# A change to a kernel

A Trainium2 kernel in Tile for eight cores. Each change is traced through the code before it is run; then its result is given, and at the end why.

## The inputs

From the reference program:

~~~python
D_MODEL = 1024
BATCH = 1
SEQ = 512
DEPTH = 1
MLA_HEADS = 8
MLA_Q_LORA = 256
MLA_KV_LORA = 256
MLA_NOPE = 64
MLA_ROPE = 32
MLA_V = 64
ROPE_THETA = 10000.0
DIL_PAIRS = ((128, 1), (512, 4), (2048, 16))
DIL_GROUPS = 3
DIL_HEADS_PER_GROUP = 4
DIL_HEAD_DIM = 128
DIL_HEADS = DIL_GROUPS * DIL_HEADS_PER_GROUP
MEM_LEN = 256
MEM_HEADS = 4
MEM_HEAD_DIM = 128
D_FF = 2816
N_BRANCHES = 3
Q_BLOCK = 128
EPS = 1e-5
ALPHA = (2 * DEPTH) ** 0.25
BETA = (8 * DEPTH) ** -0.25
MLA_OUT = MLA_HEADS * MLA_V
DIL_OUT = DIL_HEADS_PER_GROUP * DIL_HEAD_DIM
DIL_QKV = 3 * DIL_HEADS * DIL_HEAD_DIM
MEM_OUT = MEM_HEADS * MEM_HEAD_DIM
GATE_COLS = N_BRANCHES * D_MODEL
IN_SPLITS = (MLA_Q_LORA, MLA_KV_LORA, MLA_ROPE, DIL_QKV, MEM_OUT, GATE_COLS)
IN_COLS = MLA_Q_LORA + MLA_KV_LORA + MLA_ROPE + DIL_QKV + MEM_OUT + GATE_COLS
kernel_name = "hybrid_gated_mla_dilated_mem_encoder"
_first_inputs = setup_float32
_narrow_inputs = setup_float32
~~~

The reference program's inputs, by name, type and shape, before any split over the cores:

~~~text
x: bfloat16 [1, 512, 1024]
mem: bfloat16 [1, 256, 1024]
w_in: bfloat16 [1, 1024, 8736]
mla_q_norm: bfloat16 [1, 256]
mla_kv_norm: bfloat16 [1, 256]
w_uq: bfloat16 [1, 256, 768]
w_ukv: bfloat16 [1, 256, 1024]
w_mem_kv: bfloat16 [1, 1024, 1024]
w_br_mla: bfloat16 [1, 512, 1024]
w_br_dil: bfloat16 [1, 512, 1024]
w_br_mem: bfloat16 [1, 512, 1024]
w_o: bfloat16 [1, 1024, 1024]
ffn1_w_gate: bfloat16 [1, 1024, 2816]
ffn1_w_up: bfloat16 [1, 1024, 2816]
ffn1_w_down: bfloat16 [1, 2816, 1024]
ffn2_w_gate: bfloat16 [1, 1024, 2816]
ffn2_w_up: bfloat16 [1, 1024, 2816]
ffn2_w_down: bfloat16 [1, 2816, 1024]
ln1_g: bfloat16 [1, 1024]
ln1_b: bfloat16 [1, 1024]
ln2_g: bfloat16 [1, 1024]
ln2_b: bfloat16 [1, 1024]
ln3_g: bfloat16 [1, 1024]
ln3_b: bfloat16 [1, 1024]
~~~

## The kernel

This version passes the check below. Parts that the changes do not touch are left out, as marked.

~~~python
import contextlib
import numpy as np
import ml_dtypes
import concourse.bass as bass
from concourse import mybir
BF = mybir.dt.bfloat16
F32 = mybir.dt.float32
I32 = mybir.dt.int32
AF = mybir.ActivationFunctionType
OP = mybir.AluOpType
AX = mybir.AxisListType
GROUPS = [list(range(8))]
ALPHA = 2.0 ** 0.25
# ... lines 14 to 59 left out
def kernel(tc, ins, outs):
    nc = tc.nc
    V, S, G, PE, SP = nc.vector, nc.scalar, nc.gpsimd, nc.tensor, nc.sync
# ... lines 63 to 74 left out
    with contextlib.ExitStack() as es:
        W = es.enter_context(tc.sbuf_pool(name="wts", bufs=1))
        A = es.enter_context(tc.sbuf_pool(name="acts", bufs=1))
        T = es.enter_context(tc.sbuf_pool(name="tmp", bufs=2))
        P = es.enter_context(tc.psum_pool(name="ps", bufs=1))
        es.enter_context(tc.manual_schedule())
        def mmp(shape=(128, 512), dt=F32, name="mm"):
            return P.tile(list(shape), dt, name=name, tag="mm", bufs=4)
        def accp(shape=(128, 512), dt=F32, name="acc"):
            return P.tile(list(shape), dt, name=name, tag="acc", bufs=2)
        def tpp(shape=(128, 1024), dt=BF, name="tp"):
            return P.tile(list(shape), dt, name=name, tag="tp", bufs=1)
        def stp(shape=(128, 512), dt=F32, name="st"):
            return P.tile(list(shape), dt, name=name, tag="st", bufs=1)
        def mm(o, lhsT, rhs, start, stop, **k):
            return PE.matmul(o, lhsT=lhsT, rhs=rhs, start=start, stop=stop, **k)
        def evac(eng, o, i, scale=None):
            if eng == "V":
                if scale is None:
                    return V.tensor_copy(o, i)
                return V.tensor_scalar(out=o, in0=i, scalar1=scale, scalar2=None, op0=OP.mult)
            if scale is None:
                return S.copy(o, i)
            return S.activation(o, i, AF.Copy, scale=scale)
        wsrc = W.tile([128, 512], BF, name="wsrc")
        V.memset(wsrc[:], 1.0)
        epst = W.tile([128, 1], F32, name="epst")
        V.memset(epst[:], EPS)
        def preload(func):
            d = T.tile([128, 1], F32, name="preload")
            S.activation(d[:], epst[:], func)
        def warm(n, cols=512):
            ps = mmp(name="warm")
            for i in range(n):
                mm(ps[:, :cols], wsrc[:, 0:128], wsrc[:, :cols], True, True)
        hold = []
        def load(o, i, **k):
            d = SP.dma_start(out=o, in_=i, **k)
            while hold:
                tc.add_manual_dep(d.ins, hold.pop().ins.name, SYNC)
            return d
        kp = "(k p) f -> p k f"
        x_nat = W.tile([128, 4, 1024], BF, name="x_nat", tag="xw")
        xv = ins["x"][0].rearrange("(t p) d -> p t d", p=128)
        wg1 = W.tile([128, 8, 352], BF, name="wg1", tag="wg")
# ... lines 120 to 127 stand in the diff
        load(x_nat[:, 2:4, :], xv[:, 2:4, :])
        pid = SP.partition_id()
        head = pid // 2
        half = pid % 2
        pid_v = V.partition_id()
        half_v = pid_v % 2
        srcs_v = (pid_v // 2) % 2
        def load_down(i):
            wd = W.tile([128, 3, 1024], BF, name=f"wd{i}", tag="wd")
            src = ins[f"ffn{i}_w_down"][0]
            load(wd[:, 0:2, :], src[0:256, :].rearrange("(m p) d -> p m d", p=128))
            load(wd[0:96, 2, :], src[256:352, :])
            return wd
        wd1 = load_down(1)
        load(cst[:, 1:4, :], consts_d[:, 1:4, :])
        xo_nat = A.tile([64, 1024], BF, name="xo_nat")
        load(xo_nat[:], ins["x"][0].rearrange("(j r) d -> r j d", r=8)[bass.ds(pid, 1), :, :])
        eyea = W.tile([128, 128], F32, name="eyea")
        load(eyea[:], eyea_d[:])
        lnt = W.tile([128, 6, 8], BF, name="lnt")
        ln_nat = W.tile([48, 128], BF, name="ln_nat")
        for i in range(3):
            for k, nm in enumerate("gb"):
                load(ln_nat[16 * i + 8 * k:16 * i + 8 * k + 8, :], ins[f"ln{i + 1}_{nm}"][0].rearrange("(k p) -> k p", k=8))
        win = ins["w_in"][0].rearrange("(k p) c -> p k c", k=8)
        wdil = W.tile([128, 8, 9, 128], BF, name="wdil", tag="dw")
        dilv = win[:, :, 544:5152].rearrange("p k (g h c) -> p k g h c", g=9, h=4)
# ... lines 155 to 167 stand in the diff
        g_all = A.tile([128, 8, 3, 2, 32], BF, name="g_all")
        m_in = A.tile([128, 8, 64], BF, name="m_in")
# ... lines 170 to 179 stand in the diff
            inc = cc.remote_dma_broadcast_einops(o, i, remote_sem=sem, **kw)
            cc.wait_inc(sem, inc, acquire=[o if acquire is None else acquire])
        xT = W.tile([128, 8, 2, 8, 32], BF, name="xT", tag="xtw")
        def transpose_x(t):
            for h in range(2):
                tp = P.tile([128, 4, 16, 8], BF, name="tpx", tag="mm", bufs=4)
                for d in range(4):
# ... lines 187 to 198 stand in the diff
                        for dt in range(d0, d0 + 4):
# ... lines 200 to 208 stand in the diff
                k = 128 if m < 2 else 96
                ps = f.ps[m]
# ... lines 211 to 255 stand in the diff
                V.tensor_tensor(out=t1[:], in0=f.y, in1=bc(mu), op=OP.subtract)
                V.tensor_tensor(out=t1[:], in0=t1[:], in1=gb(0), op=OP.mult)
                V.reciprocal(rstd[:], rstd[:])
                V.tensor_tensor(out=t1[:], in0=t1[:], in1=bc(rstd[:]), op=OP.mult)
                r = V.tensor_tensor(out=outv, in0=t1[:], in1=gb(1), op=OP.add)
                f.t1, f.b = t1, gb(1)
# ... lines 262 to 274 stand in the diff
        transpose_x(2)
        transpose_x(3)
        rsA = fA.down("VSVS")
        tp = tpp((128, 8, 64))
        for dt in range(8):
            PE.transpose(tp[:, dt, :], xo_nat[:, 128 * dt:128 * dt + 128], ident[0:64, 0:64])
        V.tensor_copy(xoT[:], tp[:])
# ... lines 282 to 309 stand in the diff
        load(wc[:, 4:8, 0:544], win[:, 4:8, 0:544])
        cng = W.tile([128, 4], BF, name="cng")
        load(cng[:, 0:2], ins["mla_q_norm"][0].rearrange("(k p) -> p k", p=128), allow_slow_non_contiguous=True)
        load(cng[:, 2:4], ins["mla_kv_norm"][0].rearrange("(k p) -> p k", p=128), allow_slow_non_contiguous=True)
        kcs = W.tile([128, 64], F32, name="kcs")
# ... lines 315 to 320 stand in the diff
        qT = A.tile([128, 4, 2, 2, 2, 32], BF, name="qT")
        kT = A.tile([128, 2, 2, 2, 2, 32], BF, name="kT")
        kv0T = A.tile([128, 2, 2, 256], BF, name="kv0T")
        v0 = A.tile([128, 4, 128], BF, name="v0")
        v12 = A.tile([128, 2, 2, 128], BF, name="v12")
        def select(hf):
            hv = h1all[:, hf].rearrange("p (u s b) d j -> p u s b d j", u=2, s=2)
            for u in range(2):
                V.tensor_copy(h1sel[:, :, :, hf, u, :], hv[:, u, bass.ds(half_v, 1), :, :, :].rearrange("p s b d j -> p (s b) d j"))
        def proj_kv0(hf, eng):
            pk = mmp((128, 2, 256))
            for k in range(2):
                for dt in range(8):
                    mm(pk[:, k, :], wdil[:, dt, 3 + 3 * k, :], h1all[:, hf, :, dt, :], dt == 0, dt == 7)
            evac(eng, kv0T[:, :, hf, :], pk[:])
        def proj_q(hf, pq, q):
            for dt in range(8):
                mm(pq[:, q, :], wdil[:, dt, q, :] if q < 3 else wmq[:, dt, :], h1sel[:, :, dt, hf].rearrange("p b u j -> p b (u j)"), dt == 0, dt == 7)
        def evac_q(hf, pq, eng):
            evac(eng, qT[:, :, :, hf].rearrange("p q b u j -> p q b (u j)"), pq[:].rearrange("p q (b f) -> p q b f", b=2), scale=128.0 ** -0.5)
        def proj_k(hf, eng):
            pk = mmp((128, 2, 128))
            for g in range(2):
                for dt in range(8):
                    mm(pk[:, g, :], wdil[:, dt, 4 + g, :], h1sel[:, :, dt, hf].rearrange("p b u j -> p b (u j)"), dt == 0, dt == 7)
            evac(eng, kT[:, :, :, hf].rearrange("p q b u j -> p q b (u j)"), pk[:].rearrange("p q (b f) -> p q b f", b=2))
        def proj_gate(hf, b):
            pg = mmp((128, 8, 32))
            for dt in range(8):
                mm(pg[:], wgt[:, dt, 128 * b:128 * b + 128], h1all[:, hf, :, dt, :], dt == 0, dt == 7)
# ... lines 351 to 357 stand in the diff
        proj_q(0, pq, 1)
        lnB.stats()
        h1B = lnB.finish(h1own[:, 1])
        proj_q(0, pq, 2)
        proj_q(0, pq, 3)
# ... lines 363 to 369 stand in the diff
        pc = stp((128, 5, 64))
        for t in range(5):
            k = 128 if t < 4 else 64
            o = pc[:, t, :] if t < 4 else pc[64:128, t, :]
            for dt in range(8):
                mm(o, wc[:, dt, 128 * t:128 * t + k], h1own[:, :, dt, :], dt == 0, dt == 7)
        c32 = A.tile([128, 4, 64], F32, name="c32")
        csq = A.tile([128, 4, 64], BF, name="csq")
        S.activation(csq[:], pc[:, 0:4, :], AF.Square)
        kt = A.tile([128, 64], F32, name="kt")
        V.tensor_tensor(out=kt[64:128, :], in0=pc[64:128, 4, :], in1=kcs[64:128, :], op=OP.mult)
        V.tensor_tensor(out=c32[:], in0=pc[:, 0:4, :], in1=cng[:].unsqueeze(2).to_broadcast([128, 4, 64]), op=OP.mult)
        ga = [proj_gate(0, 0)]
        pst = stp((128, 3, 64))
        for q in range(2):
            for t in range(2):
                mm(pst[:, q, :], ones_c, csq[:, 2 * q + t, :], t == 0, t == 1)
        mm(pst[64:128, 2, :], lm[64:128, :], kt[64:128, :], True, True)
        crs = A.tile([128, 128], F32, name="crs")
        S.activation(crs[:].rearrange("p (q j) -> p q j", q=2), pst[:, 0:2, :], AF.Sqrt, bias=epst[:])
        S.copy(c_own[64:128, 4, :], pst[64:128, 2, :])
        V.reciprocal(crs[:], crs[:])
        for q in range(2):
            cd = V.tensor_tensor(out=c_own[:, 2 * q:2 * q + 2, :], in0=c32[:, 2 * q:2 * q + 2, :],
                                 in1=crs[:, 64 * q:64 * q + 64].unsqueeze(1).to_broadcast([128, 2, 64]), op=OP.mult)
        xchg(c_all[:], c_own[:], repeat="R p t j -> S p R t j")
        hold.append(h1B)
        wuq = W.tile([128, 2, 128], BF, name="wuq")
        load(wuq[:, :, 0:96], ins["w_uq"][0].rearrange("(k p) c -> p k c", p=128))
        wukv = W.tile([128, 2, 128], BF, name="wukv")
# ... lines 400 to 423 stand in the diff
            g()
        select(1)
        proj_kv0(1, "S")
        pq = mmp((128, 4, 128))
        for q in range(4):
            proj_q(1, pq, q)
        evac_q(1, pq, "V")
        proj_k(1, "V")
        tp = tpp((128, 4, 128))
        for k in range(4):
            PE.transpose(tp[:, k, :], kv0T[:, 1, k // 2, 128 * (k % 2):128 * (k % 2) + 128], ident)
        evac("V", v0[:], tp[:])
        G.tensor_copy(wuq[:, :, 96:112], wuq[:, :, 80:96])
        G.tensor_copy(wuq[:, :, 112:128], wuq[:, :, 64:80])
        qx = A.tile([128, 512], F32, name="qx")
        kx = A.tile([128, 512], F32, name="kx")
        vx = A.tile([128, 4, 2, 64], BF, name="vx")
        ps = mmp()
        for k in range(2):
            mm(ps[:], wuq[:, k, :], c_all[:, :, k, :], k == 0, k == 1)
        V.tensor_tensor(out=qx[:], in0=ps[:], in1=tqs[:], op=OP.mult)
        ps = mmp()
        for k in range(2):
            mm(ps[0:64, :], wukv[:, k, 0:64], c_all[:, :, 2 + k, :], k == 0, k == 1)
        S.copy(kx[0:64, :], ps[0:64, :])
        V.tensor_copy(kx[64:128, :].rearrange("p (r j) -> p r j", r=8), c_all[64:128, :, 4, :])
        ps = mmp((128, 4, 64))
        for t in range(4):
            for e in range(2):
                for k in range(2):
                    mm(ps[64 * e:64 * e + 64, t, :], c_all[:, 2 * t + e, 2 + k, :], wukv[:, k, 64:128], k == 0, k == 1)
        V.tensor_copy(vx[:, :, 0, :], ps[:])
        S.copy(vx[:, :, 1, :], ps[:])
# ... lines 457 to 463 stand in the diff
            def s1(f):
                f.ps = mmp()
                mm(f.ps[:], qx[:, 128 * f.t:128 * f.t + 128], kx[:], True, True)
            def s2(f):
                nm = T.tile([128, 1], F32, name="nm")
                V.tensor_reduce(out=nm[:], in_=f.ps[:], axis=AX.X, op=OP.max, negate=True)
                f.pr = T.tile([128, 512], BF, name="pr", bufs=3)
                f.den = T.tile([128, 1], F32, name="den", bufs=3)
                S.activation(f.pr[:], f.ps[:], AF.Exp, bias=nm[:], accum_out=f.den[:])
            def s4(f):
                rd = T.tile([128, 1], F32, name="rd")
                V.reciprocal(rd[:], f.den[:])
                V.tensor_scalar(out=f.pr[:], in0=f.pr[:], scalar1=rd[:], scalar2=None, op0=OP.mult)
            def s5(f):
                tp = tpx((128, 4, 128))
                for k in range(4):
                    PE.transpose(tp[:, k, :], f.pr[:, 128 * k:128 * k + 128], ident)
                f.pT = T.tile([128, 4, 128], BF, name="pT")
                evac("S", f.pT[:], tp[:])
            def s7(f):
# ... lines 484 to 491 stand in the diff
                f.b = b
            def s1(f):
                b = f.b
                f.ps0, f.ps1 = mmp(), mmp()
                q = lambda g: qT[:, g, b].rearrange("p h u j -> p (h u j)")
                mm(f.ps0[:], q(0), kv0T[:, 0].rearrange("p h f -> p (h f)"), True, True)
                for g in range(2):
                    mm(f.ps1[:, 128 * g:128 * g + 128], q(1 + g), kT[:, g, b].rearrange("p h u j -> p (h u j)"), True, True)
                mm(f.ps1[:, 256:512], q(3), kmT[:], True, True)
            def s2(f):
                b = f.b
                sb = T.tile([128, 768], F32, name="sb", bufs=1)
                mx = T.tile([128, 4], F32, name="mx")
                nx = T.tile([128, 2], F32, name="nx")
                V.tensor_tensor_reduce(out=sb[:, 0:512], in0=f.ps0[:], in1=bias[:, b, 0:512], scale=1.0, scalar=-3.0e38, op0=OP.add, op1=OP.max, accum_out=mx[:, 0:1])
                V.tensor_tensor_reduce(out=sb[:, 512:768], in0=f.ps1[:, 0:256], in1=bias[:, b, 512:768], scale=1.0, scalar=mx[:, 0:1], op0=OP.add, op1=OP.max, accum_out=mx[:, 1:2])
                V.tensor_reduce(out=nx[:, 1:2], in_=f.ps1[:, 256:512], axis=AX.X, op=OP.max, negate=True)
                V.tensor_scalar(out=nx[:, 0:1], in0=mx[:, 1:2], scalar1=-1.0, scalar2=None, op0=OP.mult)
                f.pr = T.tile([128, 1024], BF, name="prd")
# ... lines 511 to 513 left out
            def s4(f):
                rd = T.tile([128, 2], F32, name="rdd")
                V.reciprocal(rd[:], f.den[:])
                V.tensor_scalar(out=f.pr[:, 0:768], in0=f.pr[:, 0:768], scalar1=rd[:, 0:1], scalar2=None, op0=OP.mult)
                V.tensor_scalar(out=f.pr[:, 768:1024], in0=f.pr[:, 768:1024], scalar1=rd[:, 1:2], scalar2=None, op0=OP.mult)
            def s5(f):
                tp = tpx((128, 8, 128))
                for k in range(8):
                    PE.transpose(tp[:, k, :], f.pr[:, 128 * k:128 * k + 128], ident)
                f.pT = T.tile([128, 8, 128], BF, name="pTd")
                evac("V", f.pT[:], tp[:])
            def s7(f):
                b = f.b
                po = accp((128, 2, 2, 2, 32))
                for k in range(6):
                    mm(po[:, 0], v0[:, k, :] if k < 4 else v12[:, b, k - 4, :], f.pT[:, k, :], k == 0, k == 5)
                for k in range(2):
                    mm(po[:, 1], vm[:, k, :], f.pT[:, 6 + k, :], k == 0, k == 1)
                av = a_in[:].rearrange("p (u s b) (x j) -> p u s b x j", u=2, s=2, x=4)
                for s in range(2):
# ... lines 534 to 543 stand in the diff
                for dt in range(8):
                    mm(pv[:].rearrange("p g c -> p (g c)"), h1sel[:, b, dt].rearrange("p h u j -> p (h u j)"), wdil[:, dt, 7:9, :], dt == 0, dt == 7)
                evac("V", v12[:, b], pv[:])
# ... lines 547 to 558 stand in the diff
                mm(ps[:, 0:256], wmem[:, dt, 0, :], memT[:, dt, :], dt == 0, dt == 7)
            for mt in range(2):
                for dt in range(8):
                    mm(ps[:, 256 + 128 * mt:384 + 128 * mt], memT[:, dt, 128 * mt:128 * mt + 128], wmem[:, dt, 1, :], dt == 0, dt == 7)
            evac("V", kmT[:], ps[:, 0:256])
            evac("S", vm[:], ps[:, 256:512].rearrange("p (m c) -> p m c", m=2))
        tpi = [0]
        def tpx(shape):
# ... lines 567 to 573 stand in the diff
                if i < n:
                    its[i].s1()
                    its[i].s2()
                if 0 <= i - lags[0] < n:
                    its[i - lags[0]].s4()
                if i in fills:
                    fills[i]()
                if 0 <= i - lags[1] < n:
# ... lines 582 to 589 stand in the diff
        load(wg2[:], ins["ffn2_w_gate"][0].rearrange(kp, k=8))
# ... lines 591 to 690 stand in the diff
~~~

## The check

Each version is built for the chip and then run in the instruction-level simulator with its race detector on. The run must end, and the outputs must be finite and agree with the reference within bounds. A version can fail by a data race, a semaphore race, a deadlock, NaN or inf, wrong values, a read of memory that it has not written, or a refusal by the build. The simulator fills memory that was never written with NaN and refuses most reads of bytes that still belong to an earlier tile. Tile gives a tile its slot at its first write; tiles of one tag take their slots in the order in which the code first writes them, while other ready work may be reordered; a deadlock over slots is found when the kernel is built.

## Change 1, to the kernel above

~~~diff
--- before.py
+++ after.py
@@ -120,8 +120,9 @@
         wu1 = W.tile([128, 8, 352], BF, name="wu1", tag="wu")
         cst = W.tile([128, 4, 128], BF, name="cst")
         ident, ident4, ones_d, ones_c = (cst[:, i, :] for i in range(4))
-        load(x_nat[:, 0:2, :], xv[:, 0:2, :])
         load(cst[:, 0, :], consts_d[:, 0, :])
+        load(x_nat[:, 0, :], xv[:, 0, :])
+        load(x_nat[:, 1, :], xv[:, 1, :])
         for k in range(2):
             load(wg1[:, 4 * k:4 * k + 4, :], ins["ffn1_w_gate"][0].rearrange(kp, k=8)[:, 4 * k:4 * k + 4, :])
         load(wu1[:], ins["ffn1_w_up"][0].rearrange(kp, k=8))
@@ -155,13 +156,17 @@
         def load_dil(*gs):
             for g in gs:
                 load(wdil[:, :, g, :], dilv[:, :, g, bass.ds(head, 1), :])
-        load_dil(3, 6)
+        load_dil(3, 6, 0)
         rs_in = [A.tile([128, 8, 8, 32], BF, name=f"rsin{h}") for h in range(2)]
         rs_out = [A.tile([128, 8, 8, 32], BF, name=f"rsout{h}") for h in range(2)]
         h1own = A.tile([128, 2, 8, 32], BF, name="h1own")
         h1all = A.tile([128, 2, 8, 8, 32], BF, name="h1all")
-        h2own = A.tile([128, 2, 8, 32], BF, name="h2own")
-        h2all = h1all
+        CH = ((0, 16), (16, 48), (48, 64))
+        h2own = [A.tile([128, 8, b - a], BF, name=f"h2own{a}") for a, b in CH]
+        h1flat = h1all[:].rearrange("p h r d j -> p (h r d j)")
+        h2all = [h1flat[:, 64 * a:64 * b].rearrange("p (r d j) -> p r d j", r=8, d=8) for a, b in CH]
+        rin2 = [rs_in[i][:].rearrange("p s d j -> p (s d j)")[:, 0:64 * (b - a)].rearrange("p (s d j) -> p s d j", s=8, d=8) for i, (a, b) in zip((0, 1, 0), CH)]
+        rout2 = [rs_out[i][:].rearrange("p s d j -> p (s d j)")[:, 0:64 * (b - a)].rearrange("p (s d j) -> p s d j", s=8, d=8) for i, (a, b) in zip((0, 1, 0), CH)]
         c_own = A.tile([128, 5, 64], BF, name="c_own")
         c_all = A.tile([128, 8, 5, 64], BF, name="c_all")
         g_in = A.tile([128, 8, 3, 2, 32], BF, name="g_in")
@@ -170,10 +175,13 @@
         m_all = A.tile([128, 8, 64], BF, name="m_all")
         a_in = A.tile([128, 8, 128], BF, name="a_in")
         a_all = A.tile([128, 8, 128], BF, name="a_all")
-        f_in = [A.tile([128, 256], BF, name=f"f_in{h}") for h in range(2)]
-        f_all = [h1all[:, h].rearrange("p r d j -> p r (d j)") for h in range(2)]
+        f_in = [A.tile([4 * (b - a), 256], BF, name=f"f_in{a}") for a, b in CH]
+        f_all = [c_all[0:64].rearrange("p r t j -> p (r t j)")[:, 0:2048].rearrange("p (r f) -> p r f", r=8),
+                 h1flat[:, 0:2048].rearrange("p (r f) -> p r f", r=8),
+                 h1flat[0:64, 2048:4096].rearrange("p (r f) -> p r f", r=8)]
+        opad = A.tile([128, 8, 112], BF, name="opad")
         shared = [t[:] for t in rs_out] + [h1all[:], c_all[:], g_all[:], m_all[:], a_all[:]]
-        cc = es.enter_context(tc.collective(replica_groups=GROUPS, shared_outs=shared, sems=14))
+        cc = es.enter_context(tc.collective(replica_groups=GROUPS, shared_outs=shared, sems=17))
         sems = list(cc.sems)
         def xchg(o, i, acquire=None, **kw):
             sem = sems.pop(0)
@@ -187,12 +195,12 @@
                     PE.transpose(tp[:, d], x_nat[:, t, 128 * (4 * h + d):128 * (4 * h + d) + 128], ident)
                 evac("VS"[h], xT[:, 4 * h:4 * h + 4, t // 2, :, 16 * (t % 2):16 * (t % 2) + 16].rearrange("p d r j -> p d j r"), tp[:])
         class Ffn:
-            def __init__(f, i, hf, rhs, wg, wu, wd):
-                f.i, f.hf, f.rhs, f.w, f.wd = i, hf, rhs, (wg, wu), wd
-                f.hT = T.tile([128, 3, 256], BF, name="hT")
-                f.ps, f.vv = [], []
+            def __init__(f, n, rhs, wg, wu, wd, rin, rout):
+                f.n, f.rhs, f.w, f.wd, f.rin, f.rout = n, rhs, (wg, wu), wd, rin, rout
+                f.hT = T.tile([128, 3, 8 * n], BF, name="hT")
+                f.vv = []
             def gates(f):
-                f.ps = [mmp((128, 2, 256)) for _ in range(3)]
+                f.ps = [mmp((128, 2, 8 * f.n)) for _ in range(3)]
                 for d0 in (0, 4):
                     for m in range(3):
                         k = 128 if m < 2 else 96
@@ -200,9 +208,9 @@
                             mm(f.ps[m][:k, 0, :], f.w[0][:, dt, 128 * m:128 * m + k], f.rhs(dt), dt == 0, dt == 7)
                 for m in range(3):
                     k = 128 if m < 2 else 96
-                    th = T.tile([128, 256], F32, name="th")
+                    th = T.tile([128, 8 * f.n], F32, name="th")
                     S.activation(th[:k], f.ps[m][:k, 0, :], AF.Tanh, scale=0.5)
-                    vv = T.tile([128, 256], F32, name="vv", bufs=3)
+                    vv = T.tile([128, 8 * f.n], F32, name="vv", bufs=3)
                     V.scalar_tensor_tensor(out=vv[:k], in0=th[:k], scalar=1.0, in1=f.ps[m][:k, 0, :], op0=OP.add, op1=OP.mult)
                     f.vv.append(vv)
             def up(f, m):
@@ -211,45 +219,55 @@
                 for dt in range(8):
                     mm(ps[:k, 1, :], f.w[1][:, dt, 128 * m:128 * m + k], f.rhs(dt), dt == 0, dt == 7)
                 V.tensor_tensor(out=f.hT[:k, m, :], in0=f.vv[m][:k], in1=ps[:k, 1, :], op=OP.mult)
-            def down(f, engs="SVSV"):
-                dst = rs_in[f.hf]
-                for d2 in range(4):
-                    ps = mmp((128, 2, 8, 32))
-                    for d in range(2):
+            def down(f, engs):
+                per = 2 if f.n == 32 else 4
+                for i, e in enumerate(engs):
+                    ps = mmp((128, per, 8, f.n))
+                    for d in range(per):
                         for m in range(3):
                             k = 128 if m < 2 else 96
-                            mm(ps[:, d, :, :], f.wd[:k, m, 128 * (2 * d2 + d):128 * (2 * d2 + d) + 128], f.hT[:k, m, :], m == 0, m == 2)
-                    last = evac(engs[d2], dst[:, :, 2 * d2:2 * d2 + 2, :], ps[:].rearrange("p d r j -> p r d j"))
-                xchg(rs_out[f.hf][:], dst[:], rearrange="R p S d j -> S p R d j")
+                            c = 128 * (per * i + d)
+                            mm(ps[:, d, :, :], f.wd[:k, m, c:c + 128], f.hT[:k, m, :], m == 0, m == 2)
+                    last = evac(e, f.rin[:, :, per * i:per * i + per, :], ps[:].rearrange("p d r j -> p r d j"))
+                xchg(f.rout, f.rin, rearrange="R p S d j -> S p R d j")
                 return last
-        def rs_start(res):
-            acc = accp((128, 8, 32))
+        def rs_start(res, n=32, tag="acc"):
+            acc = P.tile([128, 8, n], F32, name="acc", tag=tag, bufs=2 if tag == "acc" else 1)
             mm(acc[:], eyea[:], res, True, False)
             return acc
-        def rs_sum(acc, hf):
+        def rs_sum(acc, rout, start=False):
             for r in range(8):
-                mm(acc[:], ident4, rs_out[hf][:, r, :, :], False, r == 7)
+                mm(acc[:], ident4, rout[:, r], start and r == 0, r == 7)
+        def rs_tree(rout, res, n):
+            t4 = T.tile([128, 4, 8, n], F32, name="t4", tag="sb", bufs=1)
+            V.tensor_tensor(out=t4[:], in0=rout[:, 0:4], in1=rout[:, 4:8], op=OP.add)
+            V.tensor_tensor(out=t4[:, 0:2], in0=t4[:, 0:2], in1=t4[:, 2:4], op=OP.add)
+            V.tensor_tensor(out=t4[:, 0], in0=t4[:, 0], in1=t4[:, 1], op=OP.add)
+            V.scalar_tensor_tensor(out=t4[:, 0], in0=t4[:, 0], scalar=0.25 / ALPHA, in1=res, op0=OP.mult, op1=OP.add)
+            y = T.tile([128, 8, n], F32, name="yt", bufs=1)
+            V.tensor_scalar(out=y[:], in0=t4[:, 0], scalar1=ALPHA, scalar2=None, op0=OP.mult)
+            return y
         class Ln:
-            def __init__(f, idx, y):
-                f.idx, f.y = idx, y
-                f.ysq = T.tile([128, 8, 32], BF, name="ysq")
-                f.ybf = T.tile([128, 8, 32], BF, name="ybf")
+            def __init__(f, idx, y, n=32):
+                f.idx, f.y, f.n = idx, y, n
+                f.ysq = T.tile([128, 8, n], BF, name="ysq")
+                f.ybf = T.tile([128, 8, n], BF, name="ybf")
                 V.tensor_copy(f.ybf[:], y)
                 S.activation(f.ysq[:], f.ybf[:], AF.Square)
             def stats(f):
-                f.st = stp((128, 2, 32))
+                f.st = stp((128, 2, f.n))
                 for k, src in enumerate((f.ybf, f.ysq)):
                     for dt in range(8):
                         mm(f.st[:, k, :], ones_d, src[:, dt, :], dt == 0, dt == 7)
             def finish(f, outv):
-                nm2 = T.tile([128, 32], F32, name="nm2")
-                rstd = T.tile([128, 32], F32, name="rstd")
-                mut = T.tile([128, 32], F32, name="mu")
+                nm2 = T.tile([128, f.n], F32, name="nm2")
+                rstd = T.tile([128, f.n], F32, name="rstd")
+                mut = T.tile([128, f.n], F32, name="mu")
                 mu = mut[:]
                 V.tensor_copy(mu, f.st[:, 0, :])
-                bc = lambda a: a.unsqueeze(1).to_broadcast([128, 8, 32])
-                gb = lambda k: lnt[:, 2 * f.idx + k, :].unsqueeze(2).to_broadcast([128, 8, 32])
-                t1 = T.tile([128, 8, 32], F32, name="ln_t1")
+                bc = lambda a: a.unsqueeze(1).to_broadcast([128, 8, f.n])
+                gb = lambda k: lnt[:, 2 * f.idx + k, :].unsqueeze(2).to_broadcast([128, 8, f.n])
+                t1 = T.tile([128, 8, f.n], F32, name="ln_t1")
                 V.scalar_tensor_tensor(out=nm2[:], in0=mu, scalar=-1.0, in1=mu, op0=OP.mult, op1=OP.mult)
                 V.tensor_tensor(out=nm2[:], in0=f.st[:, 1, :], in1=nm2[:], op=OP.add)
                 S.activation(rstd[:], nm2[:], AF.Sqrt, bias=epst[:])
@@ -262,13 +280,13 @@
                 return r
             def copy32(f, out32):
                 G.tensor_tensor(out=out32, in0=f.t1[:], in1=f.b, op=OP.add)
-        h1f = A.tile([128, 2, 8, 32], F32, name="h1f")
-        h2f = A.tile([128, 2, 8, 32], F32, name="h2f")
+        h1f = A.tile([128, 8, 64], F32, name="h1f")
+        h2f = [A.tile([128, 8, b - a], F32, name=f"h2f{a}") for a, b in CH]
         xoT = A.tile([128, 8, 64], F32, name="xoT")
         warm(8)
         transpose_x(0)
         transpose_x(1)
-        fA = Ffn(0, 0, lambda dt: xT[:, dt, 0], wg1, wu1, wd1)
+        fA = Ffn(32, lambda dt: xT[:, dt, 0], wg1, wu1, wd1, rs_in[0][:], rs_out[0][:])
         fA.gates()
         for m in range(3):
             fA.up(m)
@@ -282,28 +300,29 @@
         tp = tpp((128, 48))
         PE.transpose(tp[:], ln_nat[:], ident[0:48, 0:48])
         V.tensor_copy(lnt[:].rearrange("p a k -> p (a k)"), tp[:])
-        fB = Ffn(0, 1, lambda dt: xT[:, dt, 1], wg1, wu1, wd1)
+        fB = Ffn(32, lambda dt: xT[:, dt, 1], wg1, wu1, wd1, rs_in[1][:], rs_out[1][:])
         fB.gates()
         preload(AF.Sqrt)
-        accA = rs_start(xoT[:, :, 0:32])
-        rs_sum(accA, 0)
-        lnA = Ln(0, accA[:])
+        accA = accp((128, 8, 32))
+        rs_sum(accA, rs_out[0], True)
+        yA = T.tile([128, 8, 32], F32, name="yt", bufs=1)
+        V.scalar_tensor_tensor(out=yA[:], in0=xoT[:, :, 0:32], scalar=ALPHA, in1=accA[:], op0=OP.mult, op1=OP.add)
+        lnA = Ln(0, yA[:])
         fB.up(0)
         lnA.stats()
         h1A = lnA.finish(h1own[:, 0])
         xchg(h1all[:, 0], h1own[:, 0], repeat="R p d j -> S p R d j")
-        lnA.copy32(h1f[:, 0])
+        lnA.copy32(h1f[:, :, 0:32])
         fB.up(1)
         fB.up(2)
+        rsB = fB.down("SSSS")
         accB = rs_start(xoT[:, :, 32:64])
-        rsB = fB.down("SSSS")
         hold.append(rsA)
         wmq = W.tile([128, 8, 128], BF, name="wmq")
-        load_dil(0, 1, 2)
+        load_dil(1, 2)
         load(wmq[:], win[:, :, 5152:5664].rearrange("p k (h c) -> p k h c", h=4)[:, :, bass.ds(head, 1), :])
-        load_dil(4)
+        load_dil(4, 5)
         hold.append(h1A)
-        load_dil(5)
         wc = W.tile([128, 8, 576], BF, name="wc", tag="cw")
         load(wc[:, 0:4, 0:544], win[:, 0:4, 0:544])
         hold.append(rsB)
@@ -315,6 +334,8 @@
         load(kcs[64:128, :], kown_d[bass.ds(pid, 1), :, :])
         lm = W.tile([128, 64], F32, name="lm")
         load(lm[64:128, :], lmat_d[64:128, :])
+        mem_nat = A.tile([128, 2, 1024], BF, name="mem_nat")
+        load(mem_nat[:], ins["mem"][0].rearrange("(m p) d -> p m d", p=128))
         wgt = W.tile([128, 8, 384], BF, name="wgt")
         load(wgt[:], win[:, :, 5664:8736].rearrange("p k (r c) -> p k r c", r=8)[:, :, bass.ds(pid, 1), :])
         h1sel = A.tile([128, 2, 8, 2, 2, 32], BF, name="h1sel")
@@ -351,7 +372,7 @@
             return lambda: S.activation(g_in[:, :, b, hf, :], pg[:], AF.Tanh, scale=0.5)
         select(0)
         proj_kv0(0, "S")
-        rs_sum(accB, 1)
+        rs_sum(accB, rs_out[1])
         lnB = Ln(0, accB[:])
         pq = mmp((128, 4, 128))
         proj_q(0, pq, 0)
@@ -363,7 +384,14 @@
         evac_q(0, pq, "S")
         proj_k(0, "S")
         xchg(h1all[:, 1], h1own[:, 1], repeat="R p d j -> S p R d j")
-        lnB.copy32(h1f[:, 1])
+        lnB.copy32(h1f[:, :, 32:64])
+        memT = A.tile([128, 8, 256], BF, name="memT")
+        for mt in range(2):
+            for h in range(2):
+                tp = P.tile([128, 4, 128], BF, name="tpm", tag="mm", bufs=4)
+                for d in range(4):
+                    PE.transpose(tp[:, d, :], mem_nat[:, mt, 128 * (4 * h + d):128 * (4 * h + d) + 128], ident)
+                evac("S", memT[:, 4 * h:4 * h + 4, 128 * mt:128 * mt + 128], tp[:])
         G.tensor_copy(wc[:, :, 544:560], wc[:, :, 528:544])
         G.tensor_copy(wc[:, :, 560:576], wc[:, :, 512:528])
         G.memset(c_own[0:64, 4, :], 0.0)
@@ -400,24 +428,24 @@
         load(wukv[:], ins["w_ukv"][0].rearrange("(k p) c -> p k c", p=128))
         tqs = W.tile([128, 512], F32, name="tqs")
         load(tqs[:], tq_d[:])
+        load_dil(7)
         hold.append(cd)
-        load_dil(7, 8)
+        load_dil(8)
         slp = W.tile([128, 4], F32, name="slp")
         load(slp[:], slopes_d[bass.ds(pid, 1), :, :])
         dists = W.tile([128, 2, 768], BF, name="dists")
         load(dists[:], dist_d[bass.ds(half, 1), :, :, :])
-        mem_nat = A.tile([128, 2, 1024], BF, name="mem_nat")
-        load(mem_nat[:], ins["mem"][0].rearrange("(m p) d -> p m d", p=128))
         wmem = W.tile([128, 8, 2, 128], BF, name="wmem")
         memv = ins["w_mem_kv"][0].rearrange("(k p) (t h c) -> p k t h c", k=8, t=2, h=4)
         for t in range(2):
             load(wmem[:, :, t, :], memv[:, :, t, bass.ds(head, 1), :])
-        wbm = W.tile([128, 4, 1024], BF, name="wbm", tag="xw")
-        load(wbm[:], ins["w_br_mla"][0].rearrange("(h p) c -> p h c", p=128))
         wbd = [W.tile([128, 4, 1024], BF, name="wbdil", tag="xtw"), W.tile([128, 4, 1024], BF, name="wbmem", tag="cw")]
         load(wbd[0][:], ins["w_br_dil"][0].rearrange("(h p) c -> p h c", p=128))
         load(wbd[1][:], ins["w_br_mem"][0].rearrange("(h p) c -> p h c", p=128))
+        wbm = W.tile([128, 4, 1024], BF, name="wbm", tag="xw")
+        load(wbm[:], ins["w_br_mla"][0].rearrange("(h p) c -> p h c", p=128))
         wo = W.tile([128, 8, 1024], BF, name="wo", tag="dw")
+        wov = ins["w_o"][0].rearrange("(k p) c -> p k c", p=128)
         ga += [proj_gate(0, 1), proj_gate(0, 2)]
         preload(AF.Tanh)
         for g in ga:
@@ -457,7 +485,6 @@
         kmT = A.tile([128, 256], BF, name="kmT")
         vm = A.tile([128, 2, 128], BF, name="vm")
         bias = A.tile([128, 2, 768], F32, name="bias")
-        memT = A.tile([128, 8, 256], BF, name="memT")
         class Mla:
             def __init__(f, t):
                 f.t = t
@@ -484,8 +511,9 @@
                 po = accp((128, 128))
                 for k in range(4):
                     mm(po[:], vx[:, k].rearrange("p e c -> p (e c)"), f.pT[:, k, :], k == 0, k == 3)
-                V.tensor_scalar(out=m_in[:, 2 * f.t:2 * f.t + 2, :], in0=po[:].rearrange("p (r j) -> p r j", r=2), scalar1=slp[:, 3:4], scalar2=None, op0=OP.mult)
+                r = V.tensor_scalar(out=m_in[:, 2 * f.t:2 * f.t + 2, :], in0=po[:].rearrange("p (r j) -> p r j", r=2), scalar1=slp[:, 3:4], scalar2=None, op0=OP.mult)
                 if f.t == 3:
+                    f.last = r
                     xchg(m_all[:], m_in[:], rearrange="R p S j -> S p R j")
         class Dil:
             def __init__(f, b):
@@ -534,10 +562,10 @@
                     f.last = evac("VS"[s], av[:, :, s, b, :, :], po[:].rearrange("p x h u j -> p u (x h) j"), scale=0.5)
                 if b == 1:
                     xchg(a_all[:], a_in[:], rearrange="R p S f -> S p R f")
-        def fill_gates():
-            for b in range(3):
-                proj_gate(1, b)()
-            xchg(g_all[:].rearrange("p r b h j -> p r (b h j)"), g_in[:].rearrange("p s b h j -> p s (b h j)"), rearrange="R p S f -> S p R f", acquire=g_all[:])
+        def fill_gate(b):
+            proj_gate(1, b)()
+            if b == 2:
+                xchg(g_all[:].rearrange("p r b h j -> p r (b h j)"), g_in[:].rearrange("p s b h j -> p s (b h j)"), rearrange="R p S f -> S p R f", acquire=g_all[:])
         def fill_v12():
             for b in range(2):
                 pv = mmp((128, 2, 128))
@@ -547,12 +575,6 @@
         def fill_bias():
             for g, (lo, hi) in enumerate(((0, 512), (512, 640), (640, 768))):
                 S.activation(bias[:, :, lo:hi], dists[:, :, lo:hi], AF.Copy, scale=slp[:, g:g + 1])
-        def fill_mem_t():
-            for mt in range(2):
-                tp = tpx((128, 1024))
-                for dt in range(8):
-                    PE.transpose(tp[:, 128 * dt:128 * dt + 128], mem_nat[:, mt, 128 * dt:128 * dt + 128], ident)
-                evac("VS"[mt], memT[:, :, 128 * mt:128 * mt + 128], tp[:].rearrange("p (d t) -> p d t", d=8))
         def fill_mem_kv():
             ps = mmp()
             for dt in range(8):
@@ -567,7 +589,7 @@
             tpi[0] += 1
             return P.tile(list(shape), BF, name="tpa", tag=("tp", "st")[tpi[0] % 2], bufs=1)
         fill_bias()
-        items = [Mla(t) for t in range(4)] + [Dil(b) for b in range(2)]
+        items = [Mla(0), Mla(1), Dil(0), Dil(1), Mla(2), Mla(3)]
         def pipe(its, fills, lags=(1, 2, 3)):
             n = len(its)
             for i in range(n + lags[2]):
@@ -582,8 +604,10 @@
                     its[i - lags[1]].s5()
                 if 0 <= i - lags[2] < n:
                     its[i - lags[2]].s7()
-        pipe(items, {0: fill_v12, 1: fill_mem_t, 3: fill_mem_kv, 5: fill_gates})
-        load(wo[:], ins["w_o"][0].rearrange("(k p) c -> p k c", p=128))
+        pipe(items, {0: fill_v12, 1: fill_mem_kv, 3: lambda: fill_gate(0), 4: lambda: fill_gate(1), 5: lambda: fill_gate(2)})
+        load(wo[:, 0:4, :], wov[:, 0:4, :])
+        hold.append(items[3].last)
+        load(wo[:, 4:8, :], wov[:, 4:8, :])
         hold.append(items[-1].last)
         wg2 = W.tile([128, 8, 352], BF, name="wg2", tag="wg")
         wu2 = W.tile([128, 8, 352], BF, name="wu2", tag="wu")
@@ -591,100 +615,100 @@
         load(wu2[:], ins["ffn2_w_up"][0].rearrange(kp, k=8))
         wd2 = load_down(2)
         preload(AF.Sqrt)
+        gv = g_all[:].rearrange("p r k h j -> p (r k) (h j)").rearrange("p (b c) j -> p c b j", b=3)
+        gy = A.tile([128, 2, 8, 64], F32, name="gy")
+        mrg = A.tile([128, 8, 64], BF, name="mrg")
+        def branch(w, src):
+            ps = mmp((128, 8, 64))
+            for c in range(8):
+                for h in range(4):
+                    mm(ps[:, c, :], w[:, h, 128 * c:128 * c + 128], src[:, h], h == 0, h == 3)
+            return ps
+        def gated(o, x, ps, a, b):
+            V.scalar_tensor_tensor(out=o, in0=gv[:, :, x, a:b], scalar=1.0, in1=ps[:, :, a:b], op0=OP.add, op1=OP.mult)
+        acc2 = [rs_start(h1f[:, :, a:b], b - a, t) for (a, b), t in zip(CH, ("acc", "acc", "tp"))]
+        asel = A.tile([128, 4, 2, 64], BF, name="asel")
+        V.tensor_copy(asel[:].rearrange("p h x j -> p h (x j)"),
+                      a_all[:].rearrange("p (h s) f -> p h s f", s=2)[:, :, bass.ds(srcs_v, 1), :].rearrange("p h s f -> p h (s f)"))
+        for x in range(2):
+            gated(gy[:, x], 1 + x, branch(wbd[x], asel[:, :, x]), 0, 64)
+        G.tensor_tensor(out=gy[:, 0], in0=gy[:, 0], in1=gy[:, 1], op=OP.add)
         msel = A.tile([128, 4, 64], BF, name="msel")
         mv = m_all[:].rearrange("p (h e) j -> p h e j", e=2)
         V.tensor_tensor(out=msel[:], in0=mv[:, :, 0, :], in1=mv[:, :, 1, :], op=OP.add)
-        asel = A.tile([128, 4, 2, 64], BF, name="asel")
-        mrg = A.tile([128, 2, 8, 32], BF, name="mrg")
-        gv = g_all[:].rearrange("p r k h j -> p (r k) h j").rearrange("p (b c) h j -> p c b h j", b=3)
-        gyt = [T.tile([128, 3, 8, 32], F32, name="gy") for _ in range(2)]
-        bps = {}
-        def branch(hf, x, fin=True):
-            ts = slice(32 * hf, 32 * hf + 32)
-            ps = bps[hf, x] = mmp((128, 8, 32))
-            for c in range(8):
-                ct = slice(128 * c, 128 * c + 128)
-                for h in range(4):
-                    lhsT, rhs = (wbm[:, h, ct], msel[:, h, ts]) if x == 0 else (wbd[x - 1][:, h, ct], asel[:, h, x - 1, ts])
-                    mm(ps[:, c, :], lhsT, rhs, h == 0, h == 3)
-            if fin:
-                branch_v(hf, x)
-        def branch_v(hf, x):
-            gy = gyt[hf]
-            V.scalar_tensor_tensor(out=gy[:, x], in0=gv[:, :, x, hf, :], scalar=1.0, in1=bps[hf, x][:], op0=OP.add, op1=OP.mult)
-            if x == 1:
-                V.tensor_tensor(out=gy[:, 0], in0=gy[:, 0], in1=gy[:, 1], op=OP.add)
-            if x == 2:
-                V.tensor_tensor(out=mrg[:, hf], in0=gy[:, 0], in1=gy[:, 2], op=OP.add)
-        def w_out(hf, acc):
+        pm = branch(wbm, msel)
+        for a, b in ((0, 16), (16, 64)):
+            gated(gy[:, 1, :, a:b], 0, pm, a, b)
+            V.tensor_tensor(out=mrg[:, :, a:b], in0=gy[:, 0, :, a:b], in1=gy[:, 1, :, a:b], op=OP.add)
+        def w_out(c):
+            a, b = CH[c]
             for dt in range(8):
                 for ct in range(8):
-                    mm(acc[:, dt, :], wo[:, ct, 128 * dt:128 * dt + 128], mrg[:, hf, ct, :], False, dt == 7 and ct == 7)
-        acc2 = [rs_start(h1f[:, h]) for h in range(2)]
-        branch(0, 0)
-        branch(1, 0)
-        warm(5)
-        V.tensor_copy(asel[:].rearrange("p h x j -> p h (x j)"),
-                      a_all[:].rearrange("p (h s) f -> p h s f", s=2)[:, :, bass.ds(srcs_v, 1), :].rearrange("p h s f -> p h (s f)"))
-        branch(0, 1)
-        branch(0, 2)
-        branch(1, 1, False)
-        branch(1, 2, False)
-        yb = T.tile([128, 2, 8, 32], F32, name="yb", tag="sb", bufs=1)
-        for x in (1, 2):
-            S.copy(yb[:, x - 1], bps[1, x][:])
-        for x in (1, 2):
-            g1 = T.tile([128, 8, 32], F32, name="g1", bufs=1)
-            G.tensor_scalar(out=g1[:], in0=gv[:, :, x, 1, :], scalar1=1.0, scalar2=None, op0=OP.add)
-            G.tensor_tensor(out=g1[:], in0=g1[:], in1=yb[:, x - 1], op=OP.mult)
-            G.tensor_tensor(out=(gyt[1][:, 0] if x == 1 else mrg[:, 1]), in0=g1[:], in1=gyt[1][:, 0], op=OP.add)
-        w_out(0, acc2[0])
-        l2A = Ln(1, acc2[0][:])
-        l2A.stats()
-        l2A.finish(h2own[:, 0])
-        xchg(h2all[:, 0], h2own[:, 0], repeat="R p d j -> S p R d j")
-        w_out(1, acc2[1])
-        l2B = Ln(1, acc2[1][:])
-        warm(3)
-        l2B.stats()
-        warm(6)
-        l2B.finish(h2own[:, 1])
-        xchg(h2all[:, 1], h2own[:, 1], repeat="R p d j -> S p R d j")
-        l2A.copy32(h2f[:, 0])
-        l2B.copy32(h2f[:, 1])
+                    mm(acc2[c][:, dt, :], wo[:, ct, 128 * dt:128 * dt + 128], mrg[:, ct, a:b], False, dt == 7 and ct == 7)
+            return Ln(1, acc2[c][:], b - a)
+        def send2(c):
+            l2[c].finish(h2own[c][:])
+            xchg(h2all[c], h2own[c][:], repeat="R p d j -> S p R d j")
+        l2 = [w_out(0)]
+        warm(2)
+        l2[0].stats()
+        l2.append(w_out(1))
+        send2(0)
+        l2[1].stats()
+        l2.append(w_out(2))
+        send2(1)
         preload(AF.Tanh)
-        def store(hf, o):
-            tp = tpp((128, 2, 128))
-            for dt in range(8):
-                PE.transpose(tp[16 * dt // 32 * 32:16 * dt // 32 * 32 + 32, dt % 2, :], o[:, dt, :], ident)
-            V.tensor_copy(f_in[hf][:], tp[:].rearrange("p a b -> p (a b)"))
-            xchg(f_all[hf], f_in[hf][:], repeat="R t f -> S t R f")
-            ov = out[0].rearrange("(h j r) (q d) -> h q j r d", h=2, r=8, q=4)
+        G.memset(opad[:], 0.0)
+        l2[0].copy32(h2f[0][:])
+        l2[1].copy32(h2f[1][:])
+        l2[2].stats()
+        F = [Ffn(b - a, lambda dt, c=c: h2all[c][:, :, dt, :], wg2, wu2, wd2, rin2[c], rout2[c]) for c, (a, b) in enumerate(CH)]
+        def store(c, o):
+            a, b = CH[c]
+            n = b - a
+            if n == 32:
+                tp = tpp((128, 2, 128))
+                for dt in range(8):
+                    q = dt // 2
+                    PE.transpose(tp[32 * q:32 * q + 32, dt % 2, :], o[:, dt, :], ident)
+            else:
+                tp = tpp((64, 2, 128), F32)
+                for e in range(2):
+                    for q in range(4):
+                        mm(tp[:, e, :], opad[:, 2 * q + e, 48 - 16 * q:112 - 16 * q], ident, q == 0, q == 3)
+            V.tensor_copy(f_in[c][:], tp[:].rearrange("p a b -> p (a b)"))
+            xchg(f_all[c], f_in[c][:], repeat="R t f -> S t R f")
+            ov = out[0].rearrange("(j r) (q d) -> q j r d", r=8, q=4)
             for q in range(4):
-                (SP, (SP, S)[hf])[q % 2].dma_start(out=ov[hf, q], in_=f_all[hf][32 * q:32 * q + 32])
-        o3 = [A.tile([128, 8, 32], BF, name=f"o3{h}") for h in range(2)]
-        fA = Ffn(1, 0, lambda dt: h2all[:, 0, :, dt, :], wg2, wu2, wd2)
-        fB = Ffn(1, 1, lambda dt: h2all[:, 1, :, dt, :], wg2, wu2, wd2)
-        fA.gates()
+                (SP, (SP, S)[c == 2])[q % 2].dma_start(out=ov[q, a:b], in_=f_all[c][n * q:n * q + n])
+        def norm3(c, y):
+            n = CH[c][1] - CH[c][0]
+            f = Ln(2, y, n)
+            f.stats()
+            o = opad[:, :, 48:64] if n == 16 else T.tile([128, 8, 32], BF, name="o3")[:]
+            f.finish(o)
+            return o
+        F[0].gates()
         for m in range(3):
-            fA.up(m)
-        fA.down("VSVS")
-        fB.gates()
+            F[0].up(m)
+        send2(2)
+        l2[2].copy32(h2f[2][:])
+        F[0].down("VS")
+        F[1].gates()
+        for m in range(3):
+            F[1].up(m)
+        F[1].down("VSVS")
+        F[2].gates()
         preload(AF.Sqrt)
-        acc = rs_start(h2f[:, 0])
-        rs_sum(acc, 0)
-        l3A = Ln(2, acc[:])
-        fB.up(0)
-        l3A.stats()
-        l3A.finish(o3[0][:])
-        fB.up(1)
-        fB.up(2)
-        acc = rs_start(h2f[:, 1])
-        fB.down("SVSV")
-        store(0, o3[0])
-        warm(8, 256)
-        rs_sum(acc, 1)
-        l3B = Ln(2, acc[:])
-        l3B.stats()
-        l3B.finish(o3[1][:])
-        store(1, o3[1])
+        y = rs_tree(rout2[0], h2f[0][:], 16)
+        for m in range(3):
+            F[2].up(m)
+        o = norm3(0, y[:])
+        F[2].down("VS")
+        store(0, o)
+        y = rs_tree(rout2[1], h2f[1][:], 32)
+        store(1, norm3(1, y[:]))
+        acc = rs_start(h2f[2][:], 16)
+        warm(4, 256)
+        rs_sum(acc, rout2[2])
+        store(2, norm3(2, acc[:]))
~~~

### Trace

1. The diff in order.
   - Loads: `cst[:, 0]` goes first and the `x_nat` load is split. `load_dil` is regrouped as (3,6,0), (1,2), (4,5), (7), (8). The `mem_nat` load moves earlier.
   - `CH` cuts 64 own columns into 16, 32 and 16. `h2own` and `h2f` become lists, and `f_in` gets three entries. `h2all`, `rin2`, `rout2` and `f_all` become views of `h1all`, `rs_in`, `rs_out` and `c_all`.
   - `opad` is new, and `sems` goes from 14 to 17.
   - `Ffn`, `rs_start` and `Ln` take a size. `rs_tree` is new (tag "sb", tile "yt").
   - `accA` no longer starts from `eyea`; `yA` adds the residual.
   - `memT` is built earlier through tag "mm". The pipe order and fills change, and the `wo` load is split.
   - The tail (branches, `w_out`, norms, `store`) is rewritten for three chunks.

2. Semaphores. Each `xchg` pops one. FFN1 `down` takes 2, `h1all` 2, `c_all` 1, and `m`, `a`, `g` 3, which makes 8. `send2` takes 3, `F[c].down` 3 and `store` 3, which makes 9. The total is 17, equal to `sems=17`, and no semaphore is used twice.

3. View ranges. `h2all[c]` takes `h1flat` columns 0:1024, 1024:3072 and 3072:4096. With n=16, `r*d*j` = 8·8·16 = 1024; with n=32 it is 2048. `f_all[1]` covers 0:2048 and `f_all[2]` covers 2048:4096 on 64 partitions, so the two are disjoint. `f_all[0]` uses 2048 of the 2560 columns of `c_all`. `rin2`/`rout2` use 1024, 2048 and 1024 of 2048 columns. All bounds hold.

4. Can a peer's chunk 2 partial sums land in `rs_out[0]` while chunk 0's are still read there? `zip((0, 1, 0), CH)` makes `rout2[2]` and `rout2[0]` the same bytes. Locally, `rs_tree(rout2[0], ...)` stands before `F[2].down("VS")`, whose `xchg` passes `o` to `cc.wait_inc(sem, inc, acquire=[...])`. A collective has ready signals that its peers wait for, so the receiver's `acquire` of `o` gates the incoming write behind its earlier reads. `rin2[2]` overwrites the source of chunk 0's send; that is a local access of one tile, which Tile orders.

5. Does `f_all[1]` overwrite `h2all` still in use? A peer stores chunk 1 after `rs_tree(rout2[1])`, which needs this core's `F[1].down`, itself after the F[0] and F[1] matmuls that read columns 0:3072. `f_all[2]` likewise needs this core's `F[2].down`, after its reads of 3072:4096. `f_all[0]` lands in `c_all` after this core's `F[0].down`, long after the MLA projections. The data flow alone closes these three.

6. FFN shapes. For n=16, `per` = 4 and ps is (128,4,8,16), 512 fp32, one full bank; "VS" gives 2·4 = 8 blocks of d. For n=32, `per` = 2 with four letters, also 8. `gates` holds three mm slots of four, each (128,2,8n). Each `up` start clears the bits of its bank, but the gate half is already complete and only read. `hT` has two slots and three users in FFN2: F[2]'s first write is in `up`, after F[0].down has read slot 0. `vv` has three slots, and each trio is consumed by `up` before the next `gates`.

7. PSUM tags in the tail. `acc2` takes two "acc" slots and the only "tp" slot. Is "tp" wanted before `acc2[2]` is released? Its last read is in `l2[2].finish`, inside `send2(2)`; the next "tp" user is `store(0)`, later in the code. The earlier tpx tiles are evacuated inside the pipe. "st" has one slot: `l2[0].stats`, `send2(0)`, `l2[1].stats`, `send2(1)`, `l2[2].stats`, `send2(2)`, each read before the next write. The final `acc` is the third "acc" user, after `acc2[0]`'s norm. No slot cycle appears.

8. Ring tiles. `ysq`/`ybf` have two slots; the third `Ln` comes after `l2[0].stats`. `ln_t1` has two: `l2[0].copy32` and `l2[1].copy32` stand before `l2[2].finish`. "yt" has one slot: `norm3(0, y[:])` is finished before the second `rs_tree` writes y.

9. Accumulation flags. `rs_sum(accA, rs_out[0], True)` starts at r=0 and adds seven. `acc2[c]` starts over all 8·n columns, then `w_out` adds with start False. In `store`, each e group starts at q=0; e=1's start clears e=0's bits but not its data, which the Trainium skill on PSUM says survives a `first_mm`.

10. `opad`. `opad[:, :, 48:64]` holds the data; slice 48-16q:112-16q puts it at rows 16q to 16q+15. For q=0 that is 48:112, for q=3 it is 0:64, both inside 112. `G.memset(opad[:], 0.0)` covers the zeros. The output is [64,2,128] fp32, copied to `f_in` [64,256]. Row 16q+j, column e·128+c becomes channel 256q+128e+c, and `ov[q, a:b]` has (j, r, 256). The order matches "(j r) d" of `xo_nat`.

11. Values. `rs_tree` gives (0.25/ALPHA·sum + res)·ALPHA. Whether `ident4` is 0.25 and `eyea` is ALPHA is in left-out lines. The tanh form of SiLU needs a factor 0.5 that `vv` leaves out, so 0.25 would also need another half; the name `ident4` agrees with that. `yA` uses ALPHA with `ident4`, consistent with it.

12. Pipe. Order is Mla0, Mla1, Dil0, Dil1, Mla2, Mla3. At i=0 `fill_v12` runs, at i=1 `fill_mem_kv` writes `kmT`, and at i=2 Dil0.s1 reads it: in time. `vm` is first read at i=5. The first trip has s1, s2 of Mla0; middle trip i=3 has Dil1.s1 and Mla0.s7; last trip i=8 has Mla3.s7, which sends `m_in`. Dil1.s7 at i=6 sends `a_in`. Gates at 3, 4, 5 fill all b before g's send. `items[3].last` and `items[-1].last` both exist.

13. Holds and loads. The holds name instructions traced earlier, and none of those needs a load behind its hold: `cd` needs `wc`, `kcs`, `lm`, `cng`, all loaded sooner. Groups 3, 6, 0, 1, 2, 4, 5, 7, 8 cover all nine. `mem_nat` is loaded before the `memT` transposes; `wmem` before the pipe.

14. Branches. ps (128,8,64) fills one bank. `gy[:, 0]` and `gy[:, 1]` take gates 1 and 2; G adds them in SBUF, then V overwrites `gy[:, 1]` with gate 0, ordered by Tile. G has no PSUM operand. `mrg` columns 0:16 and 16:64 cover all reads of `CH`.

15. Space per partition. Added: gy 4096, `opad` 1792, "yt" 1024, "sb" growth 1024, one `f_in` 512. Removed: old gy 6144 and g1 1024. The net is about 1.3 KB, small; the full total cannot be formed.

16. Weighing. No certain fault was found. The riskiest access is the reuse of `rs_out[0]` for chunk 2, closed by the `acquire` in `xchg` after `rs_tree(rout2[0], ...)`. Remaining doubt lies in the constants and the space total that are left out. The forecast is a pass.

Verdict before the run: it passes the check (chance of passing: 77 in 100).

### Result

The version was refused by the build.

~~~text
ValueError: Not enough space for pool "tmp" with 32.28125 kb per partition, max_allocated=0 in MemoryType.SB. There was 31.78125 kb per partition left
Pool allocated at kernel.py:90
~~~

## Trying a fix

The message says that pool "tmp" asks for 32.28125 KB per partition, 33056 bytes, while 31.78125 KB is left: 512 bytes short. The change adds to "tmp" the tile "yt" of 8·32·4 = 1024 bytes, two slots of "o3" (1024), and 1024 in "sb", where `t4` needs 4096 against 3072 before; dropping "gy" and "g1" gives back 7168. But pool "acts" gains `gy` (4096), `opad` (1792) and a third `f_in` (512), less the two old `o3` tiles, so "tmp" has 5376 bytes less room. A repair has to free at least 512 bytes. Tag "th" already has two slots of exactly 1024 bytes, idle whenever "yt" is live; placing both "yt" tiles there frees 1024. Cutting "o3" to one slot would free exactly 512 and leave nothing.

~~~diff
--- before.py
+++ after.py
@@ -245,5 +245,5 @@
             V.tensor_tensor(out=t4[:, 0], in0=t4[:, 0], in1=t4[:, 1], op=OP.add)
             V.scalar_tensor_tensor(out=t4[:, 0], in0=t4[:, 0], scalar=0.25 / ALPHA, in1=res, op0=OP.mult, op1=OP.add)
-            y = T.tile([128, 8, n], F32, name="yt", bufs=1)
+            y = T.tile([128, 8, n], F32, name="yt", tag="th")
             V.tensor_scalar(out=y[:], in0=t4[:, 0], scalar1=ALPHA, scalar2=None, op0=OP.mult)
             return y
@@ -306,5 +306,5 @@
         accA = accp((128, 8, 32))
         rs_sum(accA, rs_out[0], True)
-        yA = T.tile([128, 8, 32], F32, name="yt", bufs=1)
+        yA = T.tile([128, 8, 32], F32, name="yt", tag="th")
         V.scalar_tensor_tensor(out=yA[:], in0=xoT[:, :, 0:32], scalar=ALPHA, in1=accA[:], op0=OP.mult, op1=OP.add)
         lnA = Ln(0, yA[:])
~~~

"tmp" falls to 31.28125 KB, 0.5 KB under the room left. Slot order holds: `yA` comes after the three "th" tiles of `fB.gates()` and is read last in `lnA.finish`, before `F[0].gates()`; both `rs_tree` tiles come after `F[2].gates()`, with no "th" behind them. The new risk is small. What remains is a fault in the rewritten tail, such as a remote write into the reused views, that the build refusal hid. Chance of passing: 80 in 100.

The patched version failed with a data race.

~~~text
concourse.bass_interp.WorkerRaceCondition: Worker process crashed during simulation: 1 (exit code 1), 2 (exit code 1), 3 (exit code 1), 4 (exit code 1), 5 (exit code 1), 6 (exit code 1), 7 (exit code 1), 8 (exit code 1)
Worker 1 raised bass_rust.RaceCondition: Multi-core race on rsout0_149: prior op issued by core 0, current op issued by core 4 (detected on core 0)
WRITE(rsout0_149) without proper synchronization with prior op READ(rsout0_149) which is core 0 DVE instruction #151, but this WRITE is only synchronized with core 0 DVE instructions through #139.
Prior Instruction I-1844 : DVE TensorTensor wait:S[DMAHOSTGEN0_88]>=64 out=[dt.float32@t4_1843_set:[[512, 128], [1, 512]]] in=[dt.bfloat16@rsout0_149_set:[[2048, 128], [1, 512]], dt.bfloat16@rsout0_149_set+512:[[2048, 128], [1, 512]]] op=AluOpType.add  update:S[DVE_88]++1 layer=timed_kernel
[cut]
~~~

### A second try, on top of the first

The first fault is gone: the kernel was built and ran. A second one, hidden by it, shows; the message is cut after the first access. Core 4's write into core 0's rsout0 is ordered only after core 0's DVE #139, while the `t4` add reading it, in `rs_tree(rout2[0], ...)`, is #151. `zip((0, 1, 0), CH)` gives `rout2[2]` the bytes of `rout2[0]`. Core 4 may push chunk 2 once core 0's `send2(2)` and `F[0].down` have arrived; both stand before `rs_tree`. `acquire` holds back only this core's own later accesses, not a peer's write, so step 4 erred. Chunk 2 can take bytes not read since FFN1. Columns 1024:2048 of `rs_out[0]` are such: their last read precedes the `h1A` exchange. The same offset separates the send sources. The other reused views are closed by data flow.

~~~diff
--- before.py
+++ after.py
@@ -166,6 +166,6 @@
         h1flat = h1all[:].rearrange("p h r d j -> p (h r d j)")
         h2all = [h1flat[:, 64 * a:64 * b].rearrange("p (r d j) -> p r d j", r=8, d=8) for a, b in CH]
-        rin2 = [rs_in[i][:].rearrange("p s d j -> p (s d j)")[:, 0:64 * (b - a)].rearrange("p (s d j) -> p s d j", s=8, d=8) for i, (a, b) in zip((0, 1, 0), CH)]
-        rout2 = [rs_out[i][:].rearrange("p s d j -> p (s d j)")[:, 0:64 * (b - a)].rearrange("p (s d j) -> p s d j", s=8, d=8) for i, (a, b) in zip((0, 1, 0), CH)]
+        rin2 = [rs_in[i][:].rearrange("p s d j -> p (s d j)")[:, o:o + 64 * (b - a)].rearrange("p (s d j) -> p s d j", s=8, d=8) for i, o, (a, b) in zip((0, 1, 0), (0, 0, 1024), CH)]
+        rout2 = [rs_out[i][:].rearrange("p s d j -> p (s d j)")[:, o:o + 64 * (b - a)].rearrange("p (s d j) -> p s d j", s=8, d=8) for i, o, (a, b) in zip((0, 1, 0), (0, 0, 1024), CH)]
         c_own = A.tile([128, 5, 64], BF, name="c_own")
         c_all = A.tile([128, 8, 5, 64], BF, name="c_all")
~~~

Chunk 0 keeps columns 0:1024 and chunk 2 takes 1024:2048 of the 2048, so the reported write no longer meets the `rs_tree` read, and no space is added. Every peer's chunk 2 push follows this core's FFN1 reads through the later exchanges. The patch brings little risk of its own. The simulation stopped near the end of the tail, so a fault in the last stores or in the values could still be hidden. Chance of passing: 85 in 100.

The patched version passed the check.

The run confirms that the space fits and that chunk 2's separate bytes remove the reported race; the patched version was not run on a chip. Both patches cure their faults and add no wait between cores. They give up only the separate slot of "yt", which now shares the ring "th". The `rin2` offset was not tested alone, so its need is not proven. The printed code shows no other place that has to be mended.

## Why change 1 failed

Two rules decide the case. The first comes from the build: all SBUF pools open at the same time must together fit in a partition, so growth in "acts" takes room from "tmp". "tmp" itself shrinks by 4096 bytes while "acts" grows by 5376, a net of 1280. With a shortfall of 512, the passing kernel had 768 bytes to spare, and that spare was all that protected it.

The second is the meaning of `acquire` in `cc.wait_inc`: it holds this core's later accesses of the acquired buffers, not a peer's write. A peer's write must be ordered after this core's last read by something the peer itself receives first. Before the change, each half of FFN2 had its own `rs_out` tile, last read in FFN1, and the later exchanges gave that order.

On a chip. The build refuses this version, so no program exists and nothing reaches a chip.

The trace in hindsight. Step 15 has the right net of about 1.3 KB; it leaves out the two old `o3` tiles, whose removal frees 1024 bytes in A, and the new "o3", which adds as much to T. Its mistake was to call the growth "small" with no measure of the spare room. The refusal later showed that this room was less than the growth.

Step 4 claimed that `acquire` gates a peer's incoming write, and step 16 rested its forecast on that. The first try's run refuted it with a race on `rs_out[0]`. Step 5 used the right test, asking what a peer must have received from this core before it can send. Put to `rout2[2]`, that test names `send2(2)` and `F[0].down`, both before `rs_tree(rout2[0], ...)`, and so finds the race. The patched version passes it, because the upper columns were last read in FFN1.

To carry over. When a change moves tiles between pools or adds buffers, sum every SBUF pool open at the same time in bytes per partition, with tags, `bufs` and padding, against the usable SBUF; a net growth near 1 KB can be decisive. When a buffer that peers write is reused, name the data or signal, sent after this core's last read, that must reach each peer, directly or through other cores, before it writes; `acquire` on this core does not supply it.
